# A change to a kernel

A Trainium2 kernel in raw Bass. Each change is traced through the code before it is run; then its result is given, and at the end why.

## The inputs

From the reference program:

~~~python
D_MODEL = 1024
BATCH = 1
SEQ = 256
DEPTH = 2
PLE_DIM = 256
NORM_EPS = 1e-6
MASK_VALUE = -1e30
SWA_Q_HEADS = 8
SWA_KV_HEADS = 2
SWA_HEAD_DIM = 64
SWA_WINDOW = 128
ROT_DIM = SWA_HEAD_DIM // 4
ROPE_THETA = 500000.0
GLA_HEADS = 4
GLA_DK = 64
GLA_DV = 128
GLA_GATE_RANK = 16
GLA_GATE_NORM = 16.0
GLA_CHUNK = 64
GDN_HEADS = 4
GDN_DK = 128
GDN_DV = 128
GDN_CONV = 4
GDN_CHUNK = 64
N_BRANCH = 3
N_GROUPS = 4
EXPERTS_PER_GROUP = 8
N_EXPERTS = N_GROUPS * EXPERTS_PER_GROUP
EXPERT_FF = 512
TOP_K = 2
MOE_BLOCK = 128
SWA_Q = SWA_Q_HEADS * SWA_HEAD_DIM
SWA_KV = SWA_KV_HEADS * SWA_HEAD_DIM
GLA_K = GLA_HEADS * GLA_DK
GLA_V = GLA_HEADS * GLA_DV
GDN_K = GDN_HEADS * GDN_DK
GDN_V = GDN_HEADS * GDN_DV
GDN_QKV = 2 * GDN_K + GDN_V
IN_SPLITS = (SWA_Q, SWA_KV, SWA_KV,
             GLA_K, GLA_K, GLA_V, GLA_GATE_RANK, GLA_V,
             GDN_QKV, GDN_HEADS, GDN_HEADS, GDN_V,
             N_BRANCH * D_MODEL)
IN_DIM = sum(IN_SPLITS)
~~~

The reference program's inputs, by name, type and shape:

~~~text
x: float32 [1, 256, 1024]
p: float32 [2, 1, 256, 256]
positions: int32 [1, 256]
attn_norm: float32 [2, 1024]
w_in: float32 [2, 1024, 7448]
q_norm: float32 [2, 64]
k_norm: float32 [2, 64]
sinks: float32 [2, 8]
gla_wa2: float32 [2, 16, 256]
gla_ba: float32 [2, 256]
gla_norm: float32 [2, 128]
gdn_conv: float32 [2, 4, 1536]
gdn_a_log: float32 [2, 4]
gdn_dt_bias: float32 [2, 4]
gdn_norm: float32 [2, 128]
w_br_a: float32 [2, 512, 1024]
w_br_b: float32 [2, 512, 1024]
w_br_c: float32 [2, 512, 1024]
w_o: float32 [2, 1024, 1024]
ffn_norm: float32 [2, 1024]
w_coarse: float32 [2, 1024, 4]
b_coarse: float32 [2, 4]
w_fine: float32 [2, 1024, 32]
b_fine: float32 [2, 32]
w_gate_e: float32 [2, 32, 1024, 512]
w_up_e: float32 [2, 32, 1024, 512]
w_down_e: float32 [2, 32, 512, 1024]
ple_norm: float32 [2, 1024]
w_ple_gate: float32 [2, 1024, 1024]
w_ple: float32 [2, 256, 1024]
~~~

## The kernel

This version passes the check below. Parts that the changes do not touch are left out, as marked.

~~~python
from contextlib import ExitStack
import numpy as np
import concourse.bass as bass
from concourse import mybir
F32 = mybir.dt.float32
I32 = mybir.dt.int32
ALU = mybir.AluOpType
ACT = mybir.ActivationFunctionType
AX = mybir.AxisListType
P = 128
D = 1024
SEQ = 256
T = SEQ // P
# ... lines 14 to 20 left out
H = 4
# ... lines 22 to 60 left out
BASE = 8
# ... lines 62 to 64 left out
def _tables():
# ... lines 66 to 72 left out
    t["base"] = _s // BASE == _c // BASE
    t["base_at"] = _s % BASE == np.arange(BASE)[None, :]
# ... lines 75 to 121 left out
def _build(nc, a, ctx):
# ... lines 123 to 140 left out
    work = sb("work", [P, 3 * SLOT + 16384])
# ... lines 142 to 157 left out
    A = Arena(work[:, 3 * SLOT:])
    scratch = Arena(work[:, 0:3 * SLOT])
    def table(name):
        o, n = TABLE_AT[name]
        return tab[:, o:o + n]
# ... lines 163 to 168 left out
    ident = table("ident")
    causal, after = table("causal"), table("after")
    ct = A.take(T, 1536)
# ... lines 172 to 191 left out
    spread = base_flat[:, 0:512].rearrange("p (m r c) -> p m r c", m=T * H, r=BASE)
    base_c, Xc, base_t = [base_flat[:, 512 + 64 * i:576 + 64 * i].rearrange("p (m c) -> p m c", m=T * H)
# ... lines 194 to 588 left out
    def _(pool):
# ... lines 590 to 592 left out
        for L in range(L_N):
# ... lines 594 to 596 left out
            for l, b in enumerate(LEVELS):
                for t in range(T):
# ... lines 599 to 602 left out
                    pool.tensor_tensor(lower[:, t], AT[:, t],
                                       table(f"level{b}").unsqueeze(1).broadcast_to([P, 4, P]),
# ... lines 605 to 610 left out
    def _(pe):
# ... lines 612 to 616 left out
        for L in range(L_N):
# ... lines 618 to 687 left out
            for t in range(T):
                last = mm(ps[:, 6, SEQ + 8 * t:SEQ + 8 * (t + 1)], beta_parts[:, t * P:(t + 1) * P], table("stack8"),
# ... lines 690 to 699 left out
            for t in range(T):
                for i, m in enumerate((causal, after, table("chunk0"), table("chunk1"))):
# ... lines 702 to 704 left out
            pe.wait_ge(s_ct.sem, s_ct.at(L, 3))
            gB = tmpA.rearrange("p t (h s) -> p t h s", h=H)
            for t in range(T):
                for hh in range(H):
                    last = mm(ps[:, 2 + t, hh * P:(hh + 1) * P], gB[:, t, hh, :], causal, start=True, stop=True)
                last.then_inc(s_Gr_p.sem, 1)
            def c_transposes(i, src, b, ready):
                ready()
                for t in range(T):
                    for hh in range(H):
                        last = tr(ps[:, b + t, hh * P:(hh + 1) * P], src[:, t, hh * P:(hh + 1) * P], ident)
                last.then_inc(s_trc_p.sem, 1)
            def k_ready():
                pe.wait_ge(s_kqn.sem, L + 1)
                pe.wait_ge(s_pj_act.sem, s_pj_act.at(L, 1))
                pe.wait_ge(s_G.sem, s_G.at(L, 2))
            c_transposes(0, ct[:, :, 512:1024], 6, k_ready)
            def kb_ready():
                pe.wait_ge(s_kb.sem, L + 1)
                pe.wait_ge(s_pj_dve.sem, s_pj_dve.at(L, 2))
            c_transposes(1, tmpk, 4, kb_ready)
            need(J_AKV)
            pe.wait_ge(s_pj_act.sem, s_pj_act.at(L, 1))
            token_major(J_AKV, 0, 0, 0, 512)
            def q_ready():
                pe.wait_ge(s_trc.sem, s_trc.at(L, 1))
            c_transposes(2, ct[:, :, 0:512], 6, q_ready)
            token_major(J_AKV, 1, 1, 0, 512).then_inc(s_static_used.sem, 1)
            for t in range(T):
                pe.wait_ge(s_trc.sem, s_trc.at(L, 2))
                pe.wait_ge(s_dm.sem, s_dm.at(L, t + 1))
                for hh in range(H):
                    last = mm(ps[:, 2 + t, hh * P:(hh + 1) * P], kT_c[:, hh, t * P:(t + 1) * P],
                              kbT_c[:, hh, t * P:(t + 1) * P], start=True, stop=True)
                last.then_inc(s_A_p.sem, 1)
            for t in range(T):
                pe.wait_ge(s_trc.sem, s_trc.at(L, 3))
                for hh in range(H):
                    last = mm(ps[:, 4 + t, hh * P:(hh + 1) * P], kT_c[:, hh, t * P:(t + 1) * P],
                              qT_c[:, hh, t * P:(t + 1) * P], start=True, stop=True)
                last.then_inc(s_at_p.sem, 1)
            def qd_ready():
                pe.wait_ge(s_qd.sem, L + 1)
            def repeat_base():
                pe.wait_ge(s_rows.sem, L + 1)
                mm(ps[:, 2, :], table("base"), base_flat[:, 0:512], start=True, stop=True).then_inc(s_base_p.sem, 1)
            units = [(J_BK, 0), (J_BK, 1), (J_AQ, 0), (J_AQ, 1)]
            def unit(i, halfway=lambda: None):
                j, t = units[i]
                if t == 0:
                    need(j)
                    pe.wait_ge(s_pj_act.sem, s_pj_act.at(L, 2 + i // 2))
                last = token_major(j, t, t, 0, 512, halfway=halfway)
                if t == 1:
                    last.then_inc(s_static_used.sem, 1)
            def turn(i):
                for t in range(T):
                    pe.wait_ge(s_XT.sem, s_XT.at(L, 2 * i + t + 1))
                    if i == 0:
                        pe.wait_ge(s_trc.sem, s_trc.at(L, 4))
                    for hh in range(H):
                        last = tr(ps[:, 6 + t, hh * P:(hh + 1) * P], XT[:, t, hh, :], ident)
                    last.then_inc(s_Xt_p.sem, 1)
            def level(l):
                for t in range(T):
                    pe.wait_ge(s_lv.sem, s_lv.at(L, 2 * l + t + 1))
                    pe.wait_ge(s_X.sem, s_X.at(L, 2 * l + t + 1))
                    for hh in range(H):
                        last = mm(ps[:, 2 + t, hh * P:(hh + 1) * P], lower[:, t, hh, :], X[:, t, hh, :],
                                  start=True, stop=True)
                    last.then_inc(s_P_p.sem, 1)
                for t in range(T):
                    pe.wait_ge(s_P.sem, s_P.at(L, 2 * l + t + 1))
                    if l == 0:
                        pe.wait_ge(s_at.sem, s_at.at(L, t + 1))
                    for hh in range(H):
                        last = mm(ps[:, 4 + t, hh * P:(hh + 1) * P], Pm[:, t, hh, :],
                                  XT[:, t, hh, :], start=True, stop=True)
                    if l == 1:
                        for hh in range(H):
# ... lines 785 to 794 stand in the diff
            unit(3)
            level(1)
            pe.wait_ge(s_pj_act.sem, s_pj_act.at(L, 4))
            for t in range(T):
                mm(ps[:, 0, t * 256:(t + 1) * 256], lr_parts[:, t * P:(t + 1) * P], wa2[:, :],
                   start=True, stop=False)
                last = mm(ps[:, 0, t * 256:(t + 1) * 256], table("ones")[0:1, :], ba_b[:, :],
                          start=False, stop=True)
            last.then_inc(s_z.sem, 1)
            level(2)
            for t in range(T):
                pe.wait_ge(s_X.sem, s_X.at(L, 2 * len(LEVELS) + t + 1))
                for hh in range(H):
                    mm(ps[:, 2 + t, hh * P:(hh + 1) * P], kg[:, t, hh * P:(hh + 1) * P], XT[:, t, hh, :],
                       start=True, stop=True)
                for hh in range(H):
                    last = mm(ps[:, 4 + t, hh * P:(hh + 1) * P], XT[:, t, hh, :],
                              ct[:, t, 1024 + hh * P:1024 + (hh + 1) * P], start=True, stop=True)
                last.then_inc(s_wu_p.sem, 1)
            def scan(n, meanwhile=lambda: None):
                t, r = n // 2, CHUNK * (n % 2)
                if n:
                    pe.wait_ge(s_S.sem, s_S.at(L, n))
                    m = CHUNK if r == 0 else P
                    for hh in range(H):
                        last = mm(ps[0:m, 6, hh * P:(hh + 1) * P], wT[:, hh, t * P:t * P + m], Sc[:, hh, :],
                                  start=True, stop=True)
                    last.then_inc(s_ws.sem, 1)
                if n:
                    for hh in range(H):
                        mm(ps[r:r + CHUNK, 2 + t, hh * P:(hh + 1) * P], qdT_c[:, hh, t * P + r:t * P + r + CHUNK],
                           Sc[:, hh, :], start=(hh == 0), stop=(hh == H - 1), skip_group_check=True)
                meanwhile()
                pe.wait_ge(s_vn.sem, s_vn.at(L, n + 1))
                if n < 3:
                    for hh in range(H):
                        last = mm(ps[:, 7, hh * P:(hh + 1) * P], kd[r:r + CHUNK, t, hh * P:(hh + 1) * P],
                                  vnew[r:r + CHUNK, t, hh * P:(hh + 1) * P], start=True, stop=True)
                    last.then_inc(s_ds.sem, 1)
                if r:
                    for half in range(2):
                        o = CHUNK * half
                        for hh in range(H):
                            last = mm(ps[o:o + CHUNK, 2 + t, hh * P:(hh + 1) * P], attG[:, t, hh, o:o + CHUNK],
                                      vnew[:, t, hh * P:(hh + 1) * P],
                                      start=(t == 0 and half == 0 and hh == 0), stop=(hh == H - 1), skip_group_check=True)
                    last.then_inc(s_oc.sem, 1)
            def gla_state_product(n):
                t, r = n // 2, CHUNK * (n % 2)
                b = 1 - n % 2
                if n == 2:
                    pe.wait_ge(s_Sb.sem, s_Sb.at(L, 1))
                for g in range(2):
                    last = mm(ps[:, b, g * 256:(g + 1) * 256], kdb[r:r + CHUNK, t, g * P:(g + 1) * P],
                              bt[r:r + CHUNK, t, 512 + g * 256:512 + (g + 1) * 256], start=True, stop=True)
                last.then_inc(s_du_p.sem, 1)
            scan(0)
            pe.wait_ge(s_wu.sem, s_wu.at(L, 2))
            pe.wait_ge(s_lar.sem, L + 1)
            for t in range(T):
                mm(ps[:, 0, t * 256:(t + 1) * 256], causal, la[:, t, :], start=True, stop=True)
            for t in range(T):
                mm(ps[:, 1, t * 256:(t + 1) * 256], after, la[:, t, :], start=True, stop=True)
            for t in range(T):
                for g in range(2):
                    for n in range(2):
                        o = 4 * g + 2 * t + n
                        last = mm(ps[:, 4, o:o + 1], la[:, t, g * P:(g + 1) * P],
                                  table("chunk0" if n == 0 else "chunk1")[:, 0:1], start=True, stop=True)
            last.then_inc(s_b_p.sem, 1)
            scan(1)
            pe.wait_ge(s_qke.sem, L + 1)
            for i, src in enumerate((qe, ke)):
                for g in range(2):
                    for t in range(T):
                        last = tr(ps[:, 4 + i, (2 * g + t) * P:(2 * g + t + 1) * P], src[:, t, g * P:(g + 1) * P], ident)
            last.then_inc(s_trb_p.sem, 1)
            gla_state_product(0)
            scan(2)
            gla_state_product(1)
# ... lines 875 to 1040 left out
            mm(ps[:, 5, 0:E], table("before"), chosen[:, 0, :], start=True, stop=True)
            mm(ps[:, 5, E:2 * E], table("before"), chosen[:, 1, :], start=True, stop=False)
            mm(ps[:, 5, E:2 * E], table("ones"), chosen[:, 0, :], start=False, stop=True)
            mm(ps[:, 5, 2 * E:3 * E], table("ones"), chosen[:, 0, :], start=True, stop=False)
            mm(ps[:, 5, 2 * E:3 * E], table("ones"), chosen[:, 1, :], start=False, stop=True).then_inc(s_pos_p.sem, 1)
# ... lines 1046 to 1210 left out
    def _(act):
        def fn(*args, **kw):
            return nc.scalar.activation(*args, **kw)
        eps, one = table("eps"), table("one")
# ... lines 1215 to 1223 left out
        for L in range(L_N):
            def rms_of_x(n, tiles=range(T)):
                for t in tiles:
# ... lines 1227 to 1237 left out
                    else:
                        fn(rms[:, t:t + 1], ss[:, t:t + 1], ACT.Sqrt, scale=4.0 / D, bias=table("eps4")
# ... lines 1240 to 1245 left out
            for g in range(3):
# ... lines 1247 to 1254 left out
                fn(ct[:, :, g * 512:(g + 1) * 512], ps[:, 2:4, :], ACT.Copy, scale=0.5
# ... lines 1256 to 1329 left out
            def o_norm(n):
# ... lines 1331 to 1336 left out
                fn(rmso[:, n], sso[:, n], ACT.Sqrt, scale=4.0 / P, bias=table("eps4")).then_inc(s_onr.sem, 1)
# ... lines 1338 to 1442 left out
    def _(dve):
        v = nc.vector
        tt, ts, stt = v.tensor_tensor, v.tensor_scalar, v.scalar_tensor_tensor
        def over(ap, shape):
            return ap.broadcast_to(shape)
# ... lines 1448 to 1485 left out
        for L in range(L_N):
# ... lines 1487 to 1514 left out
                dve.wait_ge(s_static_used.sem, chunk_used(L, J_CQ + g))
                if g:
                    dve.wait_ge(s_ct_p.sem, s_ct_p.at(L, g))
                src = ps[:, b:b + 2, :].rearrange("p a (m n) -> p (a m) n", m=2)
                for d in range(4):
                    for m in range(4):
                        w = taps[:, 4 * g + m, 3 - d:4 - d]
                        if d == 0:
                            last = ts(conv_y[:, m, :], src[:, m, :], w, None, ALU.mult)
                        else:
                            last = stt(out=conv_y[:, m, d:], in0=src[:, m, 0:SEQ - d], scalar=w,
                                       in1=conv_y[:, m, d:], op0=ALU.mult, op1=ALU.add)
                    if d < 3:
                        dve.drain()
                last.then_inc(s_conv_y.sem, 1)
                dve.wait_ge(s_conv_e.sem, s_conv_e.at(L, g + 1))
                twice_gated(conv_y, conv_e, conv_y).then_inc(s_conv_s.sem, 1)
            conv(0)
            conv(1)
            conv(2)
            dve.wait_ge(s_gexp.sem, s_gexp.at(L, 1))
            twice_gated(cg, cg, ps[:, 4:6, :]).then_inc(s_pj_dve.sem, 1)
            dve.wait_ge(s_beta_e.sem, s_beta_e.at(L, 2))
            tt(gdec, ba[:, :, 4:8], over(row("dt_bias").unsqueeze(1), [P, T, H]), ALU.add)
            ts(beta, beta, 1.0, 0.5, ALU.add, ALU.mult)
            dve.drain()
            stt(out=gabs, in0=gdec, scalar=-1.0, in1=gdec, op0=ALU.mult, op1=ALU.max).then_inc(s_g.sem, 1)
            dve.wait_ge(s_beta_e.sem, s_beta_e.at(L, 3))
            stt(out=gdec, in0=gdec, scalar=0.0, in1=gabs, op0=ALU.max, op1=ALU.add).then_inc(s_g.sem, 1)
            dve.wait_ge(s_g.sem, s_g.at(L, 2))
            stt(out=gdec, in0=gdec, scalar=-1.0, in1=over(nea.unsqueeze(1), [P, T, H]), op0=ALU.mult,
                op1=ALU.mult).then_inc(s_g.sem, 1)
            dve.wait_ge(s_g.sem, s_g.at(L, 3))
            v.tensor_copy(tmpA.rearrange("p t (h s) -> p t h s", h=H), over(gdec.unsqueeze(3), [P, T, H, P])
                          ).then_inc(s_g.sem, 1)
            def heads(ap):
                return ap.rearrange("p t (h n) -> p t h n", n=P)
            dve.wait_ge(s_ct.sem, s_ct.at(L, 3))
            for i in range(2):
                tt(kg, ct[:, :, i * 512:(i + 1) * 512], ct[:, :, i * 512:(i + 1) * 512], ALU.mult)
                dve.drain()
                last = v.tensor_reduce(ssq[:, :, 4 * i:4 * i + 4], heads(kg), AX.X, ALU.add)
                if i == 0:
                    dve.drain()
            last.then_inc(s_nsq.sem, 1)
            dve.wait_ge(s_nr.sem, L + 1)
            v.reciprocal(ssq, ssq)
            dve.drain()
            ts(ssq[:, :, 0:4], ssq[:, :, 0:4], float(128 ** -0.5), None, ALU.mult)
            dve.drain()
            qc, kc, vc = ct[:, :, 0:512], ct[:, :, 512:1024], ct[:, :, 1024:1536]
            def by_head(out, in0, scale, **kw):
                return tt(heads(out), heads(in0), over(scale.unsqueeze(3), [P, T, H, P]), ALU.mult)
            by_head(kc, kc, ssq[:, :, 4:8])
            by_head(qc, qc, ssq[:, :, 0:4]).then_inc(s_kqn.sem, 1)
            dve.drain()
            by_head(tmpk, kc, beta).then_inc(s_kb.sem, 1)
            by_head(vc, vc, beta)
            dve.wait_ge(s_gexp.sem, s_gexp.at(L, 2))
            twice_gated(br, br, ps[:, 4:6, :]).then_inc(s_pj_dve.sem, 1)
            dve.wait_ge(s_G.sem, s_G.at(L, 2))
            dve.wait_ge(s_att.sem, 16 * (L + 1))
            for t in range(T):
                dve.wait_ge(s_Gr_p.sem, s_Gr_p.at(L, t + 1))
                tt(decT[:, t], ps[:, 2 + t, :].rearrange("p (h n) -> p h n", h=H),
                   over(table("not_causal_big").unsqueeze(1), [P, 4, P]), ALU.subtract).then_inc(s_dm.sem, 1)
            tt(betaG, beta, expG[:, :, 0, :], ALU.mult)
            dve.drain()
            by_head(kg, kc, betaG)
            by_head(kd, kc, expG[:, :, 1, :])
            for t in range(T):
                dve.wait_ge(s_dec.sem, s_dec.at(L, t + 1))
                dve.wait_ge(s_A_p.sem, s_A_p.at(L, t + 1))
                tt(AT[:, t], ps[:, 2 + t, :].rearrange("p (h n) -> p h n", h=H), decT[:, t], ALU.mult
                   ).then_inc(s_A.sem, 1)
            dve.drain()
            base = over(table("base").unsqueeze(1), [P, 4, P])
            for t in range(T):
                tt(X[:, t], AT[:, t], base, ALU.mult)
            dve.drain()
# ... lines 1595 to 1605 stand in the diff
                dve.wait_ge(s_at_p.sem, s_at_p.at(L, t + 1))
                tt(attG[:, t], ps[:, 4 + t, :].rearrange("p (h n) -> p h n", h=H), decT[:, t], ALU.mult
                   ).then_inc(s_at.sem, 1)
            def heads_of(bank):
                return ps[:, bank, :].rearrange("p (h n) -> p h n", h=H)
            def gla_log_a():
                dve.wait_ge(s_z.sem, s_z.at(L, 1))
                v.tensor_copy(la.rearrange("p t n -> p (t n)"), ps[:, 0, :])
                dve.drain()
                stt(out=zab, in0=la, scalar=-1.0, in1=la, op0=ALU.mult, op1=ALU.max).then_inc(s_z.sem, 1)
            dve.wait_ge(s_base_p.sem, L + 1)
            spread_rows = ps[:, 2, :].rearrange("p (m r c) -> p m r c", m=T * H, r=BASE)
            for m in range(BASE - 1):
                rest = [P, T * H, BASE - 1 - m]
                tt(base_t[:, :, m + 1:], spread_rows[:, :, m, m + 1:], over(Xc[:, :, m:m + 1], rest), ALU.mult)
                dve.drain()
                tt(Xc[:, :, m + 1:], Xc[:, :, m + 1:], base_t[:, :, m + 1:], ALU.subtract)
                dve.drain()
            blocks = [P, 4, P // BASE, BASE]
            for t in range(T):
                tt(XT[:, t].rearrange("p h (b c) -> p h b c", c=BASE), over(Xc[:, 4 * t:4 * t + 4].unsqueeze(2), blocks),
                   over(table("base").rearrange("p (b c) -> p b c", c=BASE).unsqueeze(1), blocks), ALU.mult
                   ).then_inc(s_XT.sem, 1)
            def take_turned(i):
                for t in range(T):
                    dve.wait_ge(s_Xt_p.sem, s_Xt_p.at(L, 2 * i + t + 1))
                    v.tensor_copy(X[:, t], heads_of(6 + t)).then_inc(s_X.sem, 1)
                dve.drain()
            take_turned(0)
            for l in range(len(LEVELS)):
                if l == 2:
                    gla_log_a()
                for t in range(T):
                    dve.wait_ge(s_D_p.sem, s_D_p.at(L, 2 * l + t + 1))
                    if l == 1:
                        tt(X[:, t], X[:, t], heads_of(6 + t), ALU.subtract)
                    last = tt(XT[:, t], XT[:, t], heads_of(4 + t), ALU.subtract)
                    last.then_inc((s_XT if l == 0 else s_X).sem, 1)
                if l == 0:
                    take_turned(1)
                dve.drain()
            def scan_v(n):
                t, r = n // 2, CHUNK * (n % 2)
                rs = slice(r, r + CHUNK)
                if n == 0:
                    dve.wait_ge(s_wu_p.sem, s_wu_p.at(L, 1))
                    v.tensor_copy(vnew[rs, t, :], ps[rs, 4, :]).then_inc(s_vn.sem, 1)
                else:
                    dve.wait_ge(s_ws.sem, s_ws.at(L, n))
                    tt(vnew[rs, t, :], u[rs, t, :], ps[rs, 6, :], ALU.subtract).then_inc(s_vn.sem, 1)
            def scan_S(n):
                t = n // 2
                dve.wait_ge(s_ds.sem, s_ds.at(L, n + 1))
                new = ps[:, 7, :].rearrange("p (h n) -> p h n", h=H)
                if n == 0:
                    v.tensor_copy(Sc, new).then_inc(s_S.sem, 1)
                else:
                    tt(Sc, Sc, over(expG[:, t, 2 + n % 2, :].unsqueeze(2), [P, H, P]), ALU.mult)
                    dve.drain()
                    tt(Sc, Sc, new, ALU.add).then_inc(s_S.sem, 1)
                dve.drain()
            diag = over(table("pair_diag").unsqueeze(1), [P, 2, 256])
            def gla_state(n):
                t = n // 2
                dve.wait_ge(s_du_p.sem, s_du_p.at(L, n + 1))
                new = ps[:, 1 - n % 2, :].rearrange("p (g n) -> p g n", g=2)
                if n == 0:
                    tt(Sb[:, 0], new, diag, ALU.mult).then_inc(s_Sb.sem, 1)
                else:
                    tt(dum, new, diag, ALU.mult)
                    dve.drain()
                    for g in range(2):
                        last = stt(out=Sb[:, n, g, :], in0=Sb[:, n - 1, g, :], scalar=decB[:, g, t, n % 2:n % 2 + 1],
                                   in1=dum[:, g, :], op0=ALU.mult, op1=ALU.add)
                    last.then_inc(s_Sb.sem, 1)
                dve.drain()
            scan_v(0)
            dve.wait_ge(s_la.sem, s_la.at(L, 1))
            stt(out=la, in0=la, scalar=0.0, in1=zab, op0=ALU.min, op1=ALU.subtract).then_inc(s_la.sem, 1)
            dve.wait_ge(s_la.sem, s_la.at(L, 2))
# ... lines 1686 to 1755 left out
            for odd in range(2):
                last = stt(out=scores[:, odd:HEADS_A:2, 0:P], in0=ps[:, 4 + odd, :].rearrange("p (h n) -> p h n", n=P),
                           scalar=sc, in1=over(table("swa0").unsqueeze(1), [P, 4, P]), op0=ALU.mult, op1=ALU.add)
# ... lines 1759 to 1762 left out
            for odd, b in enumerate((6, 4)):
                last = stt(out=scores[:, odd:HEADS_A:2, P:3 * P],
                           in0=ps[:, b:b + 2, :].rearrange("p a (h n) -> p (a h) n", n=SEQ), scalar=sc,
                           in1=over(table("swa1").unsqueeze(1), [P, 4, SEQ]), op0=ALU.mult, op1=ALU.add)
# ... lines 1767 to 1817 left out
            for t in range(T):
                stt(out=oh_g[:, t, :], in0=gl[:, t, :], scalar=gmx[:, t:t + 1], in1=table("desc4"), op0=ALU.is_equal,
# ... lines 1820 to 1840 left out
            experts_iota = over(table("iota32").unsqueeze(1), [P, T, E])
# ... lines 1842 to 1851 left out
            def select(dst, at):
                for t in range(T):
                    last = tt(dst[:, t], over(uq[:, t, bass.ds(at, TILES)].unsqueeze(2), [P, TILES, CAP]),
                              over(table("place").unsqueeze(1), [P, TILES, CAP]), ALU.is_equal)
                return last
            select(sel, 0).then_inc(s_sel0.sem, 1)
            iota = table("iota32")
# ... lines 1859 to 2037 left out
~~~

## The check

Each version is built for the chip and then run in the instruction-level simulator with its race detector on. The run must end, and the outputs must be finite and agree with the reference within bounds. A version can fail by a data race, a semaphore race, a deadlock, NaN or inf, wrong values, a read of memory that it has not written, or a refusal by the build. The simulator fills memory that was never written with NaN and refuses most reads of bytes that still belong to an earlier tile.

## Change 1, to the kernel above

~~~diff
--- before.py
+++ after.py
@@ -785,10 +785,8 @@
                             last = mm(ps[:, 6 + t, hh * P:(hh + 1) * P], XT[:, t, hh, :],
                                       Pm[:, t, hh, :], start=True, stop=True)
                     last.then_inc(s_D_p.sem, 1)
-            def after_first_half():
-                c_transposes(3, ct[:, :, 0:512], 6, qd_ready)
-                repeat_base()
-            unit(0, after_first_half)
+            unit(0, repeat_base)
+            c_transposes(3, ct[:, :, 0:512], 6, qd_ready)
             unit(1, lambda: turn(0))
             level(0)
             unit(2, lambda: turn(1))
@@ -1595,11 +1593,11 @@
             for t in range(T):
                 v.tensor_reduce(base_c[:, 4 * t:4 * t + 4, :], X[:, t].rearrange("p h (b c) -> p h c b", c=BASE),
                                 AX.X, ALU.add)
+            v.tensor_copy(Xc, over(table("base_at").unsqueeze(1), [P, T * H, BASE]))
             dve.drain()
             every = [P, T * H, BASE, BASE]
             tt(spread, over(base_c.unsqueeze(2), every), over(table("base_at").unsqueeze(1).unsqueeze(3), every),
                ALU.mult).then_inc(s_rows.sem, 1)
-            v.tensor_copy(Xc, over(table("base_at").unsqueeze(1), [P, T * H, BASE]))
             dve.wait_ge(s_trc_p.sem, s_trc_p.at(L, 3))
             by_head(qc, qc, expG[:, :, 0, :]).then_inc(s_qd.sem, 1)
             for t in range(T):
~~~

### Trace

1. Hunk 1 (PE): `after_first_half` is removed. `repeat_base` (waits `s_rows`, reads `table("base")` and `base_flat[:, 0:512]`, writes bank 2, increments `s_base_p`) becomes the halfway call of `unit(0)`. `c_transposes(3, ...)` (waits `s_qd`, reads `ct[:, :, 0:512]`, writes banks 6 and 7, increments `s_trc_p`) follows all of `unit(0)`. Hunk 2 (DVE): the copy of `base_at` into `Xc` moves from after the `spread` product to before the drain preceding it.

2. Increment counts. Each layer still has four `s_trc_p` increments and one `s_base_p` increment. The fourth transposition still follows `c_transposes(2, ...)` on PE. No increment changes owner, so values such as `s_trc_p.at(L, 3)` keep their producer.

3. Can the new PE order block? PE stands at `pe.wait_ge(s_rows.sem, L + 1)`: 1 for L=0, 2 for L=1. DVE reaches that increment after both AT products, which need `s_dec` and `s_A_p` at 1 and 2. PE issued both A products earlier. DVE meets no wait between AT and `spread`, so `s_rows` arrives. Next DVE waits `s_trc_p.at(L, 3)`, produced by the already issued third transposition, writes qc and increments `s_qd`. PE's later `qd_ready` is therefore served without needing `s_base_p`.

4. DVE then takes `s_at_p` 1 and 2, issued by PE before `unit(0)`, and `s_base_p`, now issued earlier than before. It produces `s_XT` 1 and 2, which `turn(0)` in `unit(1)` needs. `turn(0)` also needs `s_trc.at(L, 4)`; transposition 4 still stands before `unit(1)`. The evacuating code is left out, but its input is issued before PE can stop at this wait. No cycle appears.

5. Is bank 2 free when `repeat_base` no longer follows the `s_qd` wait? Its previous contents are A for t=0. The DVE reader is `tt(AT[:, t], ps[:, 2 + t, :]...)`; a drain, the X products, another drain, the reductions and a third drain precede the `s_rows` increment. That wait alone covers the read. `unit(0)` itself writes bank 0 through `token_major(j, t, t, 0, 512)`, with t=0, so its unfinished group does not share bank 2 and its `has_written` bits are not cleared.

6. Bank 2 afterwards: DVE reads `spread_rows` for m=0 through 6 after `s_base_p`. The next printed PE writer is `level(0)`, which waits `s_lv` and `s_X` 1. `s_X` 1 comes from `take_turned(0)`, behind all seven trips and their drains. That reuse stays ordered.

7. Banks 6 and 7: transposition 3 (index 2) used them, and PE waited `s_trc.at(L, 3)` before the attention products. Index 3 overwrites them only after that. `turn(0)` reuses them behind `s_trc.at(L, 4)`. Both guards remain.

8. Does anything rely on `s_base_p` implying the fourth transposition? Following that wait DVE writes `base_t`, `Xc` and `XT`. Transposition 4 reads `ct` q columns and `ident`. `base_t` and `Xc` are in `base_flat`; where `XT` is placed is left out, so an alias with ct cannot be checked, and none is shown. The `ct` storage comes from its own `A.take(T, 1536)`. The q columns receive no DVE write in the printed stretch after `s_qd`.

9. `Xc` placement: `base_c` is columns 512 to 575, `Xc` 576 to 639, `base_t` 640 to 703; 8 by 8 elements is 64. The moved copy overlaps neither `base_c` nor `spread` 0 to 511. No wait stood between its two positions, only a drain and the product, so no guard against an earlier user is lost. PE's base product reads only 0:512.

10. Same-engine visibility: the VectorE page warns that consecutive operations do not make a read-after-write safe. `base_c` still has the drain before `spread` reads it. `Xc` now has that same drain before its first read at m=0. Each later m has drains after both the product and the subtraction. In layer 1 the new `Xc` write follows many drains after layer 0's readers.

11. Operands: the copy keeps shape [128, 8, 8] and f32 broadcast input in SBUF. The matmul still outputs 512 columns, one bank. The values computed are unchanged.

12. Weighing: nothing printed leads to a fault. The riskiest new access is the earlier PE write of bank 2, closed by `pe.wait_ge(s_rows.sem, L + 1)`. Residual doubt is in the left-out evacuation order and buffer aliases. The forecast is that the version will pass.

Verdict before the run: it passes the check (chance of passing: 92 in 100).

### Result

The version passed the check. It also gave the right result on a Trainium2 chip.

## Why change 1 passed

A near version failed with a data race:

~~~text
RaceCondition: Single-core race (core 0)
READ(work) without proper synchronization with prior op WRITE(work) which is DVE instruction #111, but this READ is only synchronized with DVE instructions through #110.
Prior Instruction I-6302 : DVE TensorCopy out=[dt.float32@work_set+8768:[[28864, 128], [1, 64]]] in=[dt.float32@tab_set+1255:[[2535, 128], [0, 8], [1, 8]]] 
Current Instruction I-6310 : DVE TensorTensor wait:S[base_blocks_repeated]>=1 out=[dt.float32@work_set+8833:[[28864, 128], [8, 8], [1, 7]]] in=[dt.float32@ps_set+1025:[[4096, 128], [64, 8], [1, 7]], dt.float32@work_set+8768:[[28864, 128], [8, 8], [0, 7]]] op=AluOpType.mult 
~~~

From that version to this one:

~~~diff
--- before.py
+++ after.py
@@ -1594,9 +1594,9 @@
                 v.tensor_reduce(base_c[:, 4 * t:4 * t + 4, :], X[:, t].rearrange("p h (b c) -> p h c b", c=BASE),
                                 AX.X, ALU.add)
+            v.tensor_copy(Xc, over(table("base_at").unsqueeze(1), [P, T * H, BASE]))
             dve.drain()
             every = [P, T * H, BASE, BASE]
             tt(spread, over(base_c.unsqueeze(2), every), over(table("base_at").unsqueeze(1).unsqueeze(3), every),
                ALU.mult).then_inc(s_rows.sem, 1)
-            v.tensor_copy(Xc, over(table("base_at").unsqueeze(1), [P, T * H, BASE]))
             dve.wait_ge(s_trc_p.sem, s_trc_p.at(L, 3))
             by_head(qc, qc, expG[:, :, 0, :]).then_inc(s_qd.sem, 1)
~~~

The weak place is DVE's first read of `Xc`, at m=0, which follows `dve.wait_ge(s_base_p.sem, L + 1)`. Before the change, `Xc` was written after the `spread` product that increments `s_rows`. PE reached `repeat_base` only after `qd_ready`, and `s_qd` is incremented by `by_head(qc, ...)`, issued after that copy. So `s_base_p` also vouched for the copy.

Change 1 takes the `s_qd` wait away from `repeat_base`, leaving `s_rows`. The near version kept the copy behind `spread`. Its message fits: I-6310 waits `base_blocks_repeated` >= 1 and is synchronized only through DVE #110, while the copy I-6302 is #111. That #110 is the `spread` product is likely, since it is the instruction just before the copy.

Here the copy stands before `dve.drain()`, which precedes `spread`. The drain orders it before `s_rows`, hence before `s_base_p` and the read. The VectorE page warns that a same-engine read-after-write with neither a wait nor an intervening operation is not safe. In the near version `by_head(qc, ...)` and the two `attG` products stood between the copy and the read, so the page alone does not condemn it. The checker's demand for an ordering comes from the message, and the drain and semaphore chain come from the code.

The trace in hindsight. The forecast was right. Step 10 decided it: "`Xc` now has that same drain before its first read at m=0". Step 8 asked only whether anything relied on `s_base_p` implying the fourth transposition; it did not notice that `s_base_p` had carried the copy's ordering through `s_qd`. Step 12 then named bank 2 as the riskiest access, although the near version failed on `Xc`. Steps 4, 5 and 8 rest partly on left-out lines: the evacuation, `token_major`, and the placement of `XT`. The pass settles those doubts for the checker, and the chip run gave the right result.

To carry over. When a wait on another engine is dropped from a product that signals back, list every earlier write on the receiving engine that the returned semaphore used to cover and whose bytes that engine reads or writes after its wait and before its next drain, and every earlier read so covered whose bytes it then writes, and check that each still lies before a drain or a compute instruction's increment in the remaining chain.
